# A change to a kernel

A Trainium2 kernel in Tile. Each change is traced through the code before it is run; then its result is given, and at the end why.

## The inputs

From the reference program:

~~~python
D_MODEL = 1024
BATCH = 1
SEQ = 256
DEPTH = 2
D_MIX = D_MODEL
DIFF_HEADS = 4
DIFF_HD = 32
DIL_HEADS = 4
DIL_HD = 64
DIL_PATTERNS = ((128, 1), (512, 4), (2048, 16))
MLA_HEADS = 4
MLA_Q_LORA = 384
MLA_KV_LORA = 128
MLA_NOPE = 64
MLA_ROPE = 32
MLA_V = 64
ROPE_THETA = 10000.0
SWA_HEADS = 4
SWA_KV_HEADS = 2
SWA_HD = 64
SWA_WINDOW = 128
Q_BLOCK = 128
BAND_BLOCK = 128
D_FF = 2816
N_EXPERTS = 8
TOP_K = 2
D_FF_EXPERT = 3584
MOE_BLOCK = 256
RMS_EPS = 1e-6
NEG_INF = -1e30
N_ALIBI = DIFF_HEADS + DIL_HEADS + SWA_HEADS
IN_WIDTHS = (
    DIFF_HEADS * 2 * DIFF_HD, DIFF_HEADS * 2 * DIFF_HD, DIFF_HEADS * 2 * DIFF_HD,
    DIL_HEADS * DIL_HD, DIL_HEADS * DIL_HD, DIL_HEADS * DIL_HD,
    MLA_Q_LORA, MLA_KV_LORA, MLA_ROPE,
    SWA_HEADS * SWA_HD, SWA_KV_HEADS * SWA_HD, SWA_KV_HEADS * SWA_HD,
)
IN_COLS = 2592
kernel_name = 'hybrid_parallel_heads_diff_dilated_mla_swa_moe'
_drawn_inputs = setup_inputs
def setup_inputs(seed: int = 0) -> dict:
    key = jax.random.key(seed)
    ks = jax.random.split(key, 24)
    n_dense = (DEPTH + 1) // 2
    n_moe = DEPTH // 2
    nrm = lambda k, shape, sc: jax.random.normal(k, shape, jnp.float32) * sc
    gain = lambda k, shape: 1.0 + 0.02 * jax.random.normal(k, shape, jnp.float32)
    return {
        'x': nrm(ks[0], (BATCH, SEQ, D_MODEL), 1.0),
        'attn_norm': gain(ks[1], (DEPTH, D_MODEL)),
        'w_in': nrm(ks[2], (DEPTH, D_MODEL, IN_COLS), D_MODEL ** -0.5),
        'w_out': nrm(ks[3], (DEPTH, D_MIX, D_MODEL), D_MIX ** -0.5),
        'diff_lambda': nrm(ks[4], (DEPTH, 4, DIFF_HD), 0.1),
        'diff_subln': gain(ks[5], (DEPTH, 2 * DIFF_HD)),
        'mla_q_norm': gain(ks[6], (DEPTH, MLA_Q_LORA)),
        'mla_w_uq': nrm(ks[7], (DEPTH, MLA_Q_LORA, MLA_HEADS * (MLA_NOPE + MLA_ROPE)), MLA_Q_LORA ** -0.5),
        'mla_kv_norm': gain(ks[8], (DEPTH, MLA_KV_LORA)),
        'mla_w_ukv': nrm(ks[9], (DEPTH, MLA_KV_LORA, MLA_HEADS * (MLA_NOPE + MLA_V)), MLA_KV_LORA ** -0.5),
        'swa_sinks': nrm(ks[10], (DEPTH, SWA_HEADS), 0.5),
        'ffn_norm': gain(ks[11], (DEPTH, D_MODEL)),
        'ffn_w1': nrm(ks[12], (n_dense, D_MODEL, D_FF), D_MODEL ** -0.5),
        'ffn_w3': nrm(ks[13], (n_dense, D_MODEL, D_FF), D_MODEL ** -0.5),
        'ffn_w2': nrm(ks[14], (n_dense, D_FF, D_MODEL), D_FF ** -0.5),
        'moe_router': nrm(ks[15], (n_moe, D_MODEL, N_EXPERTS), D_MODEL ** -0.5),
        'moe_w1': nrm(ks[16], (n_moe, N_EXPERTS, D_MODEL, D_FF_EXPERT), D_MODEL ** -0.5),
        'moe_w3': nrm(ks[17], (n_moe, N_EXPERTS, D_MODEL, D_FF_EXPERT), D_MODEL ** -0.5),
        'moe_w2': nrm(ks[18], (n_moe, N_EXPERTS, D_FF_EXPERT, D_MODEL), D_FF_EXPERT ** -0.5),
        'final_norm': gain(ks[19], (D_MODEL,)),
    }
def setup_inputs(seed=0):
    import zlib
    import numpy as np
    out = dict(_drawn_inputs(seed))
    spreads = {}
    factors = {'mla_q_norm': 8.0, 'mla_kv_norm': 2.954, 'final_norm': 2.841}
    for name, (base, spread) in spreads.items():
        noise = np.random.default_rng([zlib.crc32(name.encode()), seed]).standard_normal(out[name].shape)
        drawn = base * np.exp(spread * noise) if base else spread * noise
        out[name] = jnp.asarray(drawn.astype(out[name].dtype))
    for name, factor in factors.items():
        out[name] = (out[name] * factor).astype(out[name].dtype)
    return out
~~~

## The kernel

This version passes the check below. Parts that the changes do not touch are left out, as marked.

~~~python
import math
from contextlib import ExitStack
import numpy as np
import concourse.bass as bass
import concourse.tile as tile
from concourse import mybir
from concourse._compat import with_exitstack
import concourse._compat as _compat
def _quiet(msg, *args, **kwargs):
    pass
_compat.warn_once_per_call_stack = _quiet
_compat.log.warn_once_per_call_stack = _quiet
# ... lines 13 to 24 left out
S = 256
D = 1024
KC = 8
# ... lines 28 to 30 left out
FE = 3584
NJ = FE // 512
EPS = 1e-6
NEG = -1e30
UNIT = 2048
PIECE = 1024
WARM = 12
RING = 512
ONCE = ("g1", "yy")
RETIRE = {1: "g1", 3: "yy"}
FAR = 4096.0
CFG = (9, 5, 4)
MAHEAD = 4
TAHEAD = 2
SMALL = 2
C_QA, C_KA, C_VA, C_QB, C_KB, C_VB, C_CQ, C_CKV, C_KPE, C_QD, C_KD, C_VD = (
    0, 256, 512, 768, 1024, 1280, 1536, 1920, 2048, 2080, 2336, 2464)
def _chunks(w, cols):
    k = w.shape[0] // 128
    return w.reshape(k, 128, w.shape[1])[:, :, cols].transpose(1, 0, 2)
KINDS = "dlms"
ORDER = ("""
    p0 i0 j0 p1 i1 j1 p2 i2 j2 i3 p3 j3 cq0 cq1 ac cq2 rs cq3 cq c2 dk0 set cn dq0 dq1 rr dk1 dq dk c0 va0 va1 va2
    c1 va3 va u1 u0 r1 d00 sq0 r0 vb0 d00 d01 sq1 t10 d00 t00 t01 x00 x01 lq0 sq x10 d01 d00 d00 d10 vb1 d01 d10 d11
    lq1 d01 d00 d01 d10 t11 lq d11 d11 vb lk0 m00 d10 x11 sk0 m00 d11 d01 d10 d01 m00 d11 lk1 m10 d10 m00 lk d11 sk
    m01 d11 m11 m10 m10 m01 m10 m00 m01 m01 m11 s00 d11 m01 m11 s01 m10 d11 d01 m11 s00 m11 s00 d01 s00 s11 m01 m11
    wd1 m01 m11 s00 s01 s01 l00 s01 l00 l10 s11 s10 wd0 s10 s10 s01 s11 wm0 s10 s10 l00 l01 s11 s11 s01 l01 l11 l00
    s11 wm1 s01 l11 s11 l11 l01 l10 l00 l01 l10 l10 l01 ws0 l11 l10 l11 l01 l11 l11 l01 ws1 z0 a0 z1 q0 a1 e0 a2 q1
    e1 a3 e2 q2 f0 e3 f1 h0 q3 h1 fr
""", """
    cq0 ac cq1 cq2 rs cq3 cq c2 dk0 rr cn dq0 dk1 set va0 c1 c0 dq1 dk va1 va2 va3 dq va u1 r1 u0 r0 d00 sq0 vb0 t00
    d00 d01 sq1 t01 x00 sq d00 t10 x01 lq0 d01 d10 d00 d01 x10 vb1 d00 d10 d11 d10 lq1 vb t11 d01 d00 d01 m00 d10
    sk0 lq d11 d11 m00 d01 lk0 d11 x11 d10 m10 sk d11 d01 lk1 d10 m00 lk m00 d11 m01 d11 m10 m11 m10 m00 m01 m01 m10
    m01 m11 s01 m01 d11 d11 s00 m11 m10 d01 m11 s00 m11 s00 d01 s11 s00 m01 m01 m11 wd1 s00 m11 s01 s01 s01 s11 l00
    s10 wd0 l00 s01 s10 s10 s11 s10 l01 wm0 s10 s11 l10 l01 l00 s01 s11 l00 l11 s01 s11 wm1 l11 l10 l01 l11 s11 l00
    l01 l01 l10 l10 l11 ws0 l10 l11 l01 l11 l11 l01 ws1 z0 a0 a1 q0 e0 z1 a2 q1 q2 e1 a3 e2 e3 f0 f1 h0 q3 fr h1
""")
LAST = "l"
def _pieces(l):
    out = []
    for tok in ORDER[l].split():
        if tok[:-1] in ("cq", "va", "vb", "dq", "dk", "lq", "lk", "sq", "sk", "z") or tok[0] == "w":
            out.append(tok)
        elif tok in ("u0", "u1") and "up0" not in out:
            out += ["up0", "up1"]
    return out
def _layer_units(l):
    units = []
    for tok in _pieces(l):
        if units and len(units[-1]) < 2 and tok[:2] != "cq":
            units[-1].append(tok)
        else:
            units.append([tok])
    return units
def _piece_size(tok):
    return {"va": 832, "up": 768 if tok == "up0" else 896}.get(tok[:2], 1024)
def _t1_units():
    units = []
    for l in range(2):
        units += [[_piece_size(t) for t in u] for u in _layer_units(l)]
        if l == 0:
            units += [[1024, 1024]] * (3 * NF0 // 2)
    return units
def _pack_t1(w_in, w_out, w_uq, w_ukv, w1, w3, w2):
    sizes = [n for u in _t1_units() for n in u]
    units = [sum(u) for u in _t1_units()]
    starts = np.cumsum([0] + [128 * u for u in units]).tolist()
    out = np.empty(starts[-1], np.float32)
    where = []
    for i, u in enumerate(_t1_units()):
        o = 0
        for n in u:
            where.append((i, o, n))
            o += n
    done = [0]
    def put(p):
        i, o, n = where[done[0]]
        assert p.size == 128 * n, (p.shape, n)
        out[starts[i]:starts[i + 1]].reshape(128, units[i])[:, o:o + n] = p.reshape(128, n)
        done[0] += 1
# ... lines 111 to 117 stand in the diff
        if k == "va":
            c = np.concatenate([r(C_KPE, C_KPE + 32), r(C_VA, C_VA + 256), r(C_VD, C_VD + 128)])
            return _chunks(w, c)[:, 2 * i:2 * i + 2]
        if k == "vb":
            return _chunks(w, r(C_VB, C_VB + 256))[:, 4 * i:4 * i + 4]
        if k == "up":
            q = _chunks(w_uq[l], r(384))
            return q[:, 0:2] if i == 0 else np.concatenate([q[:, 2], _chunks(w_ukv[l], r(512))[:, 0]], axis=1)
        if k in ("dq", "dk", "lq", "lk", "sk"):
            c = {"dq": C_QA, "dk": C_KA, "lq": C_QB, "lk": C_KB, "sk": C_KD}[k] + 128 * i
            return _chunks(w, r(c, c + 128))
        if k == "sq":
            c = C_QD + 64 * i
            return _chunks(w, np.concatenate([r(c, c + 64), r(c + 128, c + 192)]))
        if k == "z":
            g = KINDS.index(LAST)
            return wo[:, 2 * g:2 * g + 2, 512 * i:512 * i + 512]
        return wo[:, 2 * KINDS.index(k[1]) + i]
    for l in range(2):
        for u in _layer_units(l):
            for tok in u:
                put(piece(l, tok))
        if l == 0:
            w2c = w2[0].reshape(NF0, 128, D).transpose(1, 0, 2)
            for i in range(NF0 // 2 + 1):
                for f in (2 * i, 2 * i + 1):
                    if f < NF0:
                        put(_chunks(w1[0], r(128 * f, 128 * f + 128)))
                        put(_chunks(w3[0], r(128 * f, 128 * f + 128)))
                for f in (2 * i - 2, 2 * i - 1):
                    if f >= 0:
                        put(w2c[:, f])
    assert done[0] == len(sizes)
    return out
def _pack_moe(w1, w3, w2):
    out = np.empty((E, NJ, 3, 128, 4096), np.float32)
    for e in range(E):
        for j in range(NJ):
            c = slice(512 * j, 512 * j + 512)
            out[e, j, 0] = w1[e][:, c].reshape(KC, 128, 512).transpose(1, 0, 2).reshape(128, 4096)
            out[e, j, 1] = w3[e][:, c].reshape(KC, 128, 512).transpose(1, 0, 2).reshape(128, 4096)
            out[e, j, 2] = w2[e][c].reshape(4, 128, D).transpose(1, 0, 2).reshape(128, 4096)
    out[-1, -1, 2] = w2[-1][512 * (NJ - 1):].reshape(4, 128, 2, 512).transpose(1, 2, 0, 3).reshape(128, 4096)
    return out
N_ATT = 256 + 12 * 256 + 2 * 64
N_CST = 128 + 128 + 64 + 128 + 10
def _slopes():
    s = 2.0 ** (-8.0 * (np.arange(12) + 1) / 12)
    return s[0::3].astype(np.float32), s[1::3].astype(np.float32), s[2::3].astype(np.float32)
def _consts():
    p = np.arange(128)[:, None]
    c = np.arange(256)[None, :]
    dist = 128 + p - c
    causal = np.where(dist >= 0, 0.0, NEG)
    near = (dist >= 0) & (dist <= 127)
    cnt = (dist >= 0) * ((dist <= 128) * 1.0 + (dist % 4 == 0) + (dist % 16 == 0))
    logc = np.log(np.maximum(cnt, 1.0))
    sa, sb, sd = (s.astype(np.float64) for s in _slopes())
    bias = [np.where(dist >= 0, -s * dist, NEG) for s in sa]
    bias += [np.where(cnt > 0, logc - s * dist, NEG) for s in sb]
    bias += [np.where(near, -s * dist, NEG) for s in sd]
    inv = np.float32(10000.0) ** (-np.arange(0, 32, 2, dtype=np.float32) / np.float32(32))
    ang = np.arange(256, dtype=np.float32)[:, None] * inv[None, :].astype(np.float32)
    cos = np.cos(ang).astype(np.float32).reshape(2, 128, 16).transpose(1, 0, 2)
    sin = np.sin(ang).astype(np.float32).reshape(2, 128, 16).transpose(1, 0, 2)
    rope = np.concatenate([cos, cos, -sin, sin], axis=2).reshape(128, 128)
    att = np.concatenate([causal] + bias + [rope], axis=1).astype(np.float32)
    assert att.shape[1] == N_ATT
    q = np.arange(128)[None, :]
    low = np.broadcast_to((np.arange(8)[None, :] < np.arange(8)[:, None]).reshape(1, 64), (128, 64))
    ids = np.concatenate([p - FAR, p + 128 - FAR, np.broadcast_to(128 * np.arange(8)[None, :] + 1, (128, 8))], axis=1)
    cst = np.concatenate([p == q, np.broadcast_to(q, (128, 128)), low, p < q, ids], axis=1).astype(np.float32)
    assert cst.shape[1] == N_CST
    return att, cst
P_QKV, P_LAM, P_SUB, P_SINK, P_FIN, P_MOE, N_PAR = 0, 1024, 1280, 1408, 1416, 2440, 3464
class Stream:
    def __init__(self, nc, pools, units, ahead, slots):
        self.nc = nc
        self.h_pool, self.l_pool = pools
        self.units = units
        self.pieces = [(i, o, n) for i, (_, ns) in enumerate(units)
                       for o, n in zip(np.cumsum([0] + ns[:-1]).tolist(), ns)]
        self.ahead = ahead
        self.slots = list(slots)
        self.until, self.retired = {}, []
        self.n_raw = self.n_split = self.n_get = 0
        self.raw, self.hl = {}, {}
# ... lines 205 to 208 left out
    def cut(u, a, b):
        m = (a + b) // 2
        return [slice(a, m), slice(m, b)] if u == 0 else [slice(a, b)]
# ... lines 212 to 216 left out
        self.slots = [s for s in self.slots if self.until.get(s) != name]
    def widen(self, slots, name=""):
# ... lines 219 to 221 left out
    def load_to(self, u):
        while self.n_raw <= min(u, len(self.units) - 1) and self.slots:
# ... lines 224 to 226 left out
            for sl in self.cut(self.n_raw, 0, sum(ns)):
                self.nc.sync.dma_start(t[:, sl], ap[:, sl])
            self.raw[self.n_raw] = t, slot
            self.n_raw += 1
    def split_to(self, p):
        nc = self.nc
        while self.n_split <= min(p, len(self.pieces) - 1):
# ... lines 234 to 238 left out
            for sl in self.cut(i, 0, n):
                nc.scalar.activation(h[:, sl], raw[:, sl], AF.Copy)
                nc.vector.tensor_sub(l[:, sl], raw[:, sl], h[:, sl].bitcast(F32))
# ... lines 242 to 258 left out
def trunk(ctx, tc, a, out, stop=None):
# ... lines 260 to 262 left out
    rawp = ctx.enter_context(tc.tile_pool(name="rawp", bufs=RAW, reuse_waits="tile"))
# ... lines 264 to 268 left out
    big = ctx.enter_context(tc.tile_pool(name="big", bufs=1, side="right", reuse_waits="tile"))
# ... lines 270 to 272 left out
        return rawp.tile([128, UNIT], F32, name="raw")
    def big_slot(tag):
        return lambda: big.tile([128, UNIT], F32, name="raw", tag=tag)
# ... lines 276 to 298 left out
    ps = psx.enter_context(tc.tile_pool(name="ps", bufs=1, space=PSUM, reuse_waits="tile"))
# ... lines 300 to 303 left out
        p = ps.tile([128, 512], F32, name="C")
# ... lines 305 to 312 left out
    for i in range(4):
        for sl in st.cut(i, 2 * i, 2 * i + 2):
            nc.sync.dma_start(xT[:, sl], a["xT"][:, sl])
# ... lines 316 to 338 left out
    def small_setup():
        lam_s = trp.tile([128, 2, 2, 32], F32, name="lam_s", tag="sqx")
        for l in range(2):
            for m in range(2):
                dve.tensor_mul(lam_s[:, l, m, :], lam_v[:, l, 2 * m, :], lam_v[:, l, 2 * m + 1, :])
            dve.tensor_scalar(subln[:, l, :], sub_v[:, l, :], 1.0 - lam_init[l], None, op0=ALU.mult)
# ... lines 345 to 349 left out
        dve.tensor_scalar(neg_sink, sink_v, -1.0, None, op0=ALU.mult)
    def rsqrt(ss, n, cols):
# ... lines 352 to 355 left out
        for i, v in enumerate(ns):
            dve.tensor_scalar(m[:, w * i:w * i + w], ss[:, w * i:w * i + w], 1.0 / v, EPS, op0=ALU.mult, op1=ALU.add)
# ... lines 358 to 363 left out
    def split_evac(h, l, src):
        act.activation(h, src, AF.Copy)
        dve.tensor_sub(l, src, h.bitcast(F32))
# ... lines 367 to 373 left out
    def residual(b, bank):
        c2 = slice(2 * b, 2 * b + 2)
        dve.tensor_add(xT[:, c2], bank.rearrange("p (c t) -> p c t", c=2), xT[:, c2])
    def enter(g, b):
        for i in (2 * b, 2 * b + 1):
            act.activation(xh[:, i], xT[:, i], AF.Copy, scale=gains[:, g, i:i + 1])
            dve.scalar_tensor_tensor(xl[:, i], xT[:, i], gains[:, g, i:i + 1], xh[:, i].bitcast(F32),
                                     op0=ALU.mult, op1=ALU.subtract)
# ... lines 382 to 391 left out
    def rstd_col(bank):
# ... lines 393 to 396 left out
        return rsqrt(p[:, 0:2], D, 2)
    def rstd_row(bank, rs):
        p = bank()
        for t in range(2):
            pe.transpose(p[:, 128 * t:128 * t + 128], rs[:, t:t + 1].to_broadcast([128, 128]), ident)
# ... lines 402 to 404 left out
    def accumulate(acc, wh, wl, rh, rl, kcs, chunks, first, last):
        for c in chunks:
            for i, (h, lo) in enumerate(zip(rh, rl)):
                o = acc[c // 2][:, 256 * (c % 2):256 * (c % 2) + 256]
                wsl = (slice(None), i, slice(128 * (c - chunks[0]), 128 * (c - chunks[0]) + 128))
# ... lines 410 to 430 left out
    def layer(l):
        at = ExitStack()
        ap = at.enter_context(tc.tile_pool(name=f"att{l}", bufs=1, side="right", reuse_waits="tile"))
        asm = at.enter_context(tc.tile_pool(name=f"asm{l}", bufs=1, side="right", reuse_waits="tile"))
        acc, b3, pob = bankA, bankB, bankC
        ac = ap.tile([128, N_ATT], F32, name="ac")
        causal = ac[:, 0:256]
        table = ac[:, 256:3328].rearrange("p (h k) -> p h k", h=12)
        rope = ac[:, 3328:3456].rearrange("p (t k) -> p t k", t=2)
        gm = ap.tile([128, 512], F32, name="gm", tag="pT", bufs=2)
# ... lines 441 to 458 left out
        def proj_T(name, scale=1.0, n_tiles=2):
# ... lines 460 to 470 left out
            def done():
                d = ap.tile([128, 2, 256], F32, name=name, tag="qk", bufs=4)
                dve.scalar_tensor_tensor(d[:, :n_tiles],
                                         box[0][:, :256 * n_tiles].rearrange("p (i t) -> p i t", t=256), scale,
                                         Rrow[:, None, :].to_broadcast([128, n_tiles, S]), op0=ALU.mult, op1=ALU.mult)
# ... lines 476 to 482 left out
        def c_squares():
            rs = v["rs"]
            v["c"], v["rc"] = [], []
            for t, p in enumerate(v["cq"]):
                c = ap.tile([128, 512], F32, name="cqn", tag="e", bufs=3)
                ss = asm.tile([128, 2], F32, name="mss", bufs=2)
# ... lines 489 to 493 left out
        def c_norm():
            rs = v["rs"]
            for t, p in enumerate(v["cq"]):
                r, c = v["rc"][t], v["c"][t]
                dve.tensor_scalar(r[:, 0:2], r[:, 0:2], rs[:, t:t + 1], None, op0=ALU.mult)
                dve.scalar_tensor_tensor(c[:, :384], p[:, :384], r[:, 0:1], gm[:, :384], op0=ALU.mult, op1=ALU.mult)
                dve.scalar_tensor_tensor(c[:, 384:], p[:, 384:], r[:, 1:2], gm[:, 384:], op0=ALU.mult, op1=ALU.mult)
        def done_va(outs):
            v["kpe"], v["va"], v["vd"] = [], [], []
            for t, p in enumerate(outs):
# ... lines 504 to 507 left out
                v["vd"].append(kv[:, 288:416])
        def done_vb(outs):
            v["vb"] = []
            for t, p in enumerate(outs):
                vb = ap.tile([128, 256], F32, name="vb", bufs=2)
                act.activation(vb, p, AF.Copy, scale=v["rs"][:, t:t + 1])
                v["vb"].append(vb)
        def lat(t):
# ... lines 516 to 518 left out
            ch = ap.tile([128, 4, 128], F32R, name="cTh", tag="pT", bufs=2)
            cl = ap.tile([128, 4, 128], F32R, name="cTl", tag="s", bufs=2)
            split_evac(ch, cl, p.rearrange("p (c t) -> p c t", c=4))
            v["cT", t] = ch, cl
        def bc(x, n=4):
            return x[:, None, :].to_broadcast([128, n, x.shape[-1]])
        def up(t):
            if "upw" not in v:
                v["upw"] = st.get(), st.get()
                v["vm"], v["mqk"] = {}, {}
# ... lines 529 to 537 left out
        def rotary(t):
# ... lines 539 to 541 left out
            v_ = ap.tile([128, 4, 64], F32, name="vm", bufs=2)
# ... lines 543 to 559 left out
            v["vm"][t] = v_.rearrange("p h d -> p (h d)")
            v["mqk"][t] = q_, k_
        def up_T(t, i):
# ... lines 563 to 566 left out
            for hh in range(4):
                pe.transpose(p[:96, 128 * hh:128 * hh + 128], v["mqk"][t][i][:, hh, :], ident)
# ... lines 569 to 572 left out
                           p[:96].rearrange("p (h t) -> p h t", h=4), AF.Copy, scale=(96 ** -0.5, 1.0)[i])
        oT_h = big.tile([128, KC, S], F32R, name="oTh", tag="oTh")
        oT_l = big.tile([128, KC, S], F32R, name="oTl", tag="oTl")
        po = []
        def w_out(g, k):
            first = not po
            if first:
                po.extend(acc() for b in range(4))
            h, lo = st.get()
            accumulate(po, h[:, None, :], lo[:, None, :], [oT_h[:, k]], [oT_l[:, k]], [k], range(KC), first, False)
        def w_last(c):
            g = KINDS.index(LAST)
            h, lo = (w.rearrange("p (k n) -> p k n", n=512) for w in st.get())
            accumulate(po, h, lo, [oT_h[:, 2 * g], oT_h[:, 2 * g + 1]], [oT_l[:, 2 * g], oT_l[:, 2 * g + 1]],
                       [2 * g, 2 * g + 1], range(4 * c, 4 * c + 4), False, True)
        for b in range(4):
            parts[f"i{b}"] = lambda b=b: enter(0, b)
            parts[f"p{b}"] = lambda b=b: st.split_to(b)
            parts[f"j{b}"] = lambda b=b: squares(b)
        proj_nat("cq", 2, 512, lambda outs: v.update(cq=outs))
        parts["rs"] = set_rs
        parts["rr"] = lambda: rstd_row(b3, v["rs"])
        parts["c2"] = c_squares
        parts["cn"] = c_norm
        parts["ac"] = lambda: nc.sync.dma_start(ac, a["att"])
        parts["set"] = small_setup
        proj_T("dq", 32 ** -0.5)
        proj_T("dk")
        proj_nat("va", 2, 416, done_va)
        for t in range(2):
            parts[f"c{t}"] = lambda t=t: lat(t)
            parts[f"u{t}"] = lambda t=t: up(t)
            parts[f"r{t}"] = lambda t=t: rotary(t)
            for i in range(2):
                parts[f"t{t}{i}"] = lambda t=t, i=i: up_T(t, i)
                parts[f"x{t}{i}"] = lambda t=t, i=i: up_evac(t, i)
        proj_T("sq", 0.125)
        proj_T("sk", n_tiles=1)
        proj_nat("vb", 4, 256, done_vb)
        proj_T("lq", 0.125)
        proj_T("lk")
        for g, kind in enumerate(KINDS):
            for i in range(2):
                parts[f"w{kind}{i}"] = lambda g=g, i=i: w_out(g, 2 * g + i)
        for c in range(2):
            parts[f"z{c}"] = lambda c=c: w_last(c)
        for b in range(4):
            parts[f"a{b}"] = lambda b=b: residual(b, po[b])
            parts[f"e{b}"] = lambda b=b: enter(2, b)
            parts[f"q{b}"] = lambda b=b: squares(b)
        for i in range(2):
            parts[f"f{i}"] = lambda i=i: gate_up(i, 0)
            parts[f"h{i}"] = lambda i=i: gate_up(i, 1)
        parts["fr"] = lambda: first_gu.append(rstd_col(pob))
        def soft(bank, w, bias, den, init):
            s = ap.tile([128, 512], F32, name="s", tag="s", bufs=2)
            e = ap.tile([128, 512], F32, name="e", tag="e", bufs=3)
            nm = asm.tile([128, 2], F32, name="nm", bufs=4)
            for i in range(2):
                sl = slice(i * w, i * w + w)
                dve.tensor_tensor_reduce(s[:, sl], bank[:, sl], bias(i), -1.0, init(i), ALU.add, ALU.min,
                                         nm[:, i:i + 1])
            def exp():
                for i in range(2):
                    sl = slice(i * w, i * w + w)
                    act.activation(e[:, sl], s[:, sl], AF.Exp, bias=nm[:, i:i + 1], scale=-1.0,
                                   accum_out=den[:, i:i + 1])
            return e[:, :2 * w].rearrange("p (i k) -> p i k", i=2), nm, exp
        def transposed(ev, kb):
            n = 2 * kb
            p = b3()
            for i in range(n):
                pe.transpose(p[:, 128 * i:128 * i + 128],
                             ev[:, i // kb, 128 * (i % kb):128 * (i % kb) + 128], ident)
            yield
            d = ap.tile([128, 512], F32, name="pT", tag="pT", bufs=2)
            act.activation(d[:, :128 * n], p[:, :128 * n], AF.Copy)
            return d[:, :128 * n].rearrange("p (i b q) -> p i b q", i=2, b=kb)
        def values(out, pT, hh, t, vals, vsl):
            for i, h in enumerate(hh):
# ... lines 653 to 658 stand in the diff
                pe.transpose(p[:, 128 * c:128 * c + 128], on[:, 128 * c:128 * c + 128], ident)
            yield
            sl = (slice(None), slice(2 * g, 2 * g + 2), slice(128 * t, 128 * t + 128))
            split_evac(oT_h[sl], oT_l[sl], p[:, :256].rearrange("p (c t) -> p c t", c=2))
        def h4(x):
# ... lines 664 to 669 stand in the diff
        def attend(g, t, b, score, vals, vsl, heads, bias, sinks=False):
            w = 128 * (t + 1)
            hs = heads[b]
            hh = range(4)[hs]
            bank = b3()
            for i, h in enumerate(hh):
                score(bank[:, i * w:(i + 1) * w], h, t, w)
            d = asm.tile([128, 4], F32, name="dn", bufs=4)
            ev, nm, exp = soft(bank, w, lambda i: bias(hh[i])[:, 256 - w:], d,
                          lambda i: neg_sink[:, l, hh[i]:hh[i] + 1] if sinks else 3e38)
            yield
            exp()
            if sinks:
# ... lines 683 to 704 stand in the diff
            hh = range(4)[odd_even[b]]
            pr = []
            for m in range(2):
                bank = b3()
                for i, h in enumerate(hh):
                    r0 = 64 * (h % 2) + 32 * m
                    pe.matmul(bank[:, i * w:(i + 1) * w], tok(qa[r0:r0 + 32, h // 2], t),
                              ka[r0:r0 + 32, h // 2, :w], start=True, stop=True, tile_position=(r0, 0))
                d = asm.tile([128, 4], F32, name="dn", bufs=4)
                ev, _, exp = soft(bank, w, lambda i: table[:, hh[i], 256 - w:], d, lambda i: 3e38)
                pr.append((ev, d, exp))
            yield
            for _, _, exp in pr:
                exp()
            yield
            (e1, d1, _), (e2, d2, _) = pr
            dve.reciprocal(d1[:, 0:2], d1[:, 0:2])
            dve.reciprocal(d2[:, 0:2], d2[:, 0:2])
            dve.tensor_scalar(d2[:, 0:2], d2[:, 0:2], neg_lam[:, l:l + 1], None, op0=ALU.mult)
            for i in range(2):
                dve.tensor_scalar(e2[:, i], e2[:, i], d2[:, i:i + 1], None, op0=ALU.mult)
                dve.scalar_tensor_tensor(e1[:, i], e1[:, i], d1[:, i:i + 1], e2[:, i], op0=ALU.mult, op1=ALU.add)
            yield
            pT = yield from transposed(e1, t + 1)
            if b == 0:
                held[0, t] = pob()
            out = held[0, t]
            yield
            values(out, pT, hh, t, v["va"], head)
            if b == 0:
                return
            on = ap.tile([128, 256], F32, name="on", bufs=2)
            sq = ap.tile([128, 256], F32, name="sqd")
            ss = asm.tile([128, 4], F32, name="dss", bufs=2)
            act.activation(on, out[:, :256], AF.Copy)
            act.activation(sq, on, AF.Square)
            yield
            dve.tensor_reduce(ss, h4(sq), AX, ALU.add)
            r = rsqrt(ss, 64, 4)
            dve.tensor_mul(h4(on), h4(on), subln[:, l, None, :].to_broadcast([128, 4, 64]))
            dve.tensor_mul(h4(on), h4(on), r[:, 0:4, None].to_broadcast([128, 4, 64]))
            yield
            yield from finish(0, t, on)
        def s_dil(o, h, t, w):
            r0 = 64 * (h % 2)
            pe.matmul(o, tok(v["lq"][r0:r0 + 64, h // 2], t), v["lk"][r0:r0 + 64, h // 2, :w], start=True, stop=True)
        def s_mla(o, h, t, w):
            pe.matmul(o, tok(v["mqT"][:, h], t), v["mkT"][:, h, :w], start=True, stop=True)
        def s_swa(o, h, t, w):
            r0 = 64 * (h // 2)
            pe.matmul(o, tok(v["sq"][r0:r0 + 64, h % 2], t), v["sk"][r0:r0 + 64, 0, :w], start=True, stop=True)
        def unit(g, t, b):
# ... lines 757 to 766 stand in the diff
        last_x = max(i for i, k in enumerate(order) if k in ("lk1", "lq1", "vb1", "sq1", "sk0", "va3"))
        last_m = max(i for i, k in enumerate(order) if k[0] == "m") + 1
        for i, k in enumerate(order):
            if l == 1 and i == last_x + 1:
                st.widen([big_slot("xh"), big_slot("xl")])
            if l == 1 and i == last_m:
                st.widen([big_slot("mqk")])
            if k in parts:
                if l == 0 or k != "set" and k[0] not in "eqfh":
                    parts[k]()
            else:
                if k not in alive:
                    alive[k] = unit(KINDS.index(k[0]), int(k[1]), int(k[2]))
                next(alive[k], None)
        at.close()
    def ffn0():
        with tc.tile_pool(name="ffn", bufs=1, side="right", reuse_waits="tile") as fp:
            mm = bankB
            rt = fp.tile([128, KC, E], F32, name="rt")
            tri = fp.tile([128, 202], F32, name="tri")
            nc.sync.dma_start(rt, a["router"])
            nc.sync.dma_start(tri, a["cst"][:, 256:458])
            dve.tensor_mul(rg, rt, gains[:, 3, :, None].to_broadcast([128, KC, E]))
            dve.tensor_copy(trib, tri[:, 64:192])
            dve.tensor_copy(ids, tri[:, 192:202])
            dve.tensor_copy(lowb, tri[:, 0:64].rearrange("p (e j) -> p e j", e=E))
            py = [bankA() for b in range(4)]
            hid = {}
            def g1(f):
                p = first_gu[0] if f == 0 else mm()
                for i in range(2) if f else ():
                    h, lo = st.get()
                    hv, lv = (w.rearrange("p (k n) -> p k n", n=128) for w in (h, lo))
                    o = p[:, 256 * i:256 * i + 256]
                    for k in range(KC):
                        pe.matmul(o, hv[:, k], xh[:, k], start=k == 0, stop=False)
                        pe.matmul(o, hv[:, k], xl[:, k], start=False, stop=False)
                        pe.matmul(o, lv[:, k], xh[:, k], start=False, stop=k == KC - 1)
                if f == 0:
                    return p
                if f == 1:
                    rstd_row(bankC, first_gu[-1])
                    gated(0, first_gu[0])
                gated(f, p)
            def gated(f, p):
                gu = fp.tile([128, 2, S], F32, name="gu", bufs=2)
                sg = fp.tile([128, S], F32, name="sg", bufs=2)
                th = fp.tile([128, S], F32R, name="th", bufs=4)
                tl = fp.tile([128, S], F32R, name="tl", bufs=4)
                dve.tensor_mul(gu, p.rearrange("p (i t) -> p i t", i=2), Rrow[:, None, :].to_broadcast([128, 2, S]))
                act.activation(sg, gu[:, 0], AF.Silu)
                dve.tensor_mul(sg, gu[:, 1], sg)
                act.activation(th, sg, AF.Copy)
                dve.tensor_sub(tl, sg, th.bitcast(F32))
                hid[f] = (th, tl)
            def g2(f):
                h, lo = st.get()
                th, tl = hid.pop(f)
                accumulate(py, h[:, None, :], lo[:, None, :], [th], [tl], [f], range(KC), f == 0, f == NF0 - 1)
            for i in range(NF0 // 2 + 1):
                if stop == "s0" and i == 2:
                    return
                for f in (2 * i, 2 * i + 1):
                    if f < NF0:
                        g1(f)
                for f in (2 * i - 2, 2 * i - 1):
                    if f >= 0:
                        g2(f)
            for b in range(4):
                residual(b, py[b])
                enter(1, b)
                squares(b)
    def moe():
        tr.close()
        mp = ctx.enter_context(tc.tile_pool(name="moe", bufs=1, reuse_waits="tile"))
        ms = ctx.enter_context(tc.tile_pool(name="moes", bufs=1, reuse_waits="tile"))
        dram = ctx.enter_context(tc.tile_pool(name="dram", bufs=1, space=bass.MemoryType.DRAM))
        x_rows = dram.tile([S, D], F32, name="x_rows")
        y_rows = dram.tile([(E - 1) * 128, D], F32, name="y_rows")
        def mp_slot(tag):
            return lambda: mp.tile([128, UNIT], F32, name="raw", tag=tag)
# ... lines 848 to 852 left out
        row = mp.tile([128, D], F32, name="row")
        nc.sync.dma_start(row, bcast(P_MOE, D))
        nat = [[bankA() for q in range(2)] for t in range(2)]
        xx = mp.tile([128, 2, D], F32, name="xx")
# ... lines 857 to 878 left out
        le = lg[:, :, :, None].to_broadcast(b4)
        lj = lg[:, :, None, :].to_broadcast(b4)
# ... lines 881 to 883 left out
        dve.tensor_mul(eq_, eq_, lowb[:, None].to_broadcast(b4))
# ... lines 885 to 890 left out
        all_ones = onesb.to_broadcast([128, 128])
# ... lines 892 to 900 left out
        def onehot(e):
            s = []
            for t in range(2):
                o = mp.tile([128, 128], F32, name="oh", bufs=4)
                dve.tensor_scalar(o, iota, pos[:, t, e:e + 1], mask[:, t, e:e + 1],
                                  op0=ALU.is_equal, op1=ALU.mult)
# ... lines 907 to 915 left out
        rs = rsqrt(ss, D, 2)
# ... lines 917 to 923 left out
        def x_out(t):
            xg = mp.tile([128, D], F32, name="xg")
# ... lines 926 to 928 left out
        def gates():
            for t in range(2):
                dve.tensor_scalar(lg[:, t], lg[:, t], rs[:, t:t + 1], None, op0=ALU.mult)
            gm = ms.tile([128, 2, 2], F32, name="gmx")
            dve.tensor_reduce(gm[:, 0], lg, AX, ALU.max)
            dve.tensor_tensor(gate, lg, gm[:, 0, :, None].to_broadcast([128, 2, E]), op=ALU.subtract)
# ... lines 935 to 937 left out
            dve.reciprocal(gm[:, 1], gm[:, 1])
            dve.tensor_tensor(gate, gate, gm[:, 1, :, None].to_broadcast([128, 2, E]), op=ALU.mult)
# ... lines 940 to 942 left out
        def places():
# ... lines 944 to 946 left out
            dve.tensor_tensor(w[0], pos[:, :, :n], ids[:, None, 2:2 + n].to_broadcast([128, 2, n]), op=ALU.add)
            dve.tensor_scalar(w[1], pos[:, :, :n], -0.5, None, op0=ALU.is_gt)
            dve.scalar_tensor_tensor(w[1], pos[:, :, :n], 127.5, w[1], op0=ALU.is_lt, op1=ALU.mult)
            for r in range(2):
                dve.scalar_tensor_tensor(w[2], rank[:, :, :n], float(r), w[1], op0=ALU.is_equal, op1=ALU.mult)
# ... lines 952 to 957 left out
            dve.tensor_scalar(far, sm, 0.5, FAR, op0=ALU.is_lt, op1=ALU.mult)
            dve.scalar_tensor_tensor(take, sm, -1.0, far, op0=ALU.add, op1=ALU.add)
        psx.close()
        ps = ctx.enter_context(tc.tile_pool(name="psm", bufs=1, space=PSUM, reuse_waits="tile"))
# ... lines 962 to 966 left out
        class Final:
# ... lines 968 to 971 left out
            def part(self, c, src):
                if c == 0:
                    both = mp.tile([128, 2, D], F32, name="g", tag=f"g{(E - 1) % 2}")
                    self.y = [both[:, t] for t in range(2)]
                sl = slice(512 * c, 512 * c + 512)
# ... lines 977 to 980 left out
                for t in range(2):
                    i, o = slice(2 * c + t, 2 * c + t + 1), slice(t, t + 1)
                    if c == 0:
                        dve.tensor_scalar(m[:, o], self.ss[:, i], 1.0 / D, EPS, op0=ALU.mult, op1=ALU.add)
                    else:
                        dve.scalar_tensor_tensor(m[:, i], self.ss[:, i], 1.0 / D, m[:, o], op0=ALU.mult, op1=ALU.add)
                        pool.tensor_tensor(m[:, o], m[:, i], half[:, o], op=ALU.pow)
                    dve.tensor_mul(y[t][:, sl], src[t], self.row[:, sl])
                if c == 1:
                    for t in range(2):
                        act.activation(y[t][:, :384], y[t][:, :384], AF.Copy, scale=m[:, t:t + 1])
                        dve.tensor_scalar(y[t][:, 384:], y[t][:, 384:], m[:, t:t + 1], None, op0=ALU.mult)
                        nc.sync.dma_start(out[128 * t:128 * t + 128], y[t])
        class Slots:
# ... lines 995 to 1000 left out
            def gather(self, ks, bank):
                p = bank()
                for c, k in enumerate(ks):
# ... lines 1004 to 1007 left out
            def gathered(self, ks):
                for half in range(2):
                    for c, k in enumerate(ks):
# ... lines 1011 to 1013 left out
                        else:
                            dve.scalar_tensor_tensor(self.gl[:, k], o, g, self.gh[:, k].bitcast(F32),
                                                     op0=ALU.mult, op1=ALU.subtract)
# ... lines 1017 to 1028 left out
            def fetch(self):
                self.xg = mp.tile([128, D], F32, name="xg")
# ... lines 1031 to 1038 left out
            def turned(self, q):
                if q == 0:
                    self.place()
                split_evac(self.gh[:, 4 * q:4 * q + 4], self.gl[:, 4 * q:4 * q + 4],
# ... lines 1043 to 1050 left out
        def experts(half, st):
# ... lines 1052 to 1062 left out
            def hidden(e, j):
# ... lines 1064 to 1067 left out
                def evac():
# ... lines 1069 to 1074 left out
                    split_evac(th, tl, p.rearrange("p (c t) -> p c t", c=4))
                    TT[e, j] = th, tl
                st.defer(1, evac)
            def g1(e, j, first, second):
# ... lines 1079 to 1083 left out
                def gated():
                    hd = mp.tile([128, 512], F32, name="hd")
                    dve.scalar_tensor_tensor(hd, pu, G[e].rsl, sg, op0=ALU.mult, op1=ALU.mult)
                    HT[e, j] = hd
                st.defer(1, gated)
            def g2(e, j, extra):
                if j == 0:
                    Y[e] = [mm(), mm()]
                for i in range(4):
                    h, lo = st.get()
                    th, tl = TT[e, j]
                    for s in range(2):
                        c, k = (i // 2, 2 * (i % 2) + s) if (e, j) == steps[-1] else (s, i)
                        sl = slice(512 * s, 512 * s + 512)
                        mm3(Y[e][c], th[:, k], tl[:, k], h[:, sl], lo[:, sl], j + k == 0, j == NJ - 1 and k == 3)
                    for fn in extra.get(i, ()):
                        fn()
                if j == NJ - 1 and e < E - 1:
                    ys = mp.tile([128, D], F32, name="yy")
# ... lines 1103 to 1113 left out
            def collect():
                for t in range(2):
                    yg.append(big.tile([128, 2, D], F32, name="yg", tag=("oTh", "oTl")[t]))
# ... lines 1117 to 1121 left out
            def add(t, r):
                dve.scalar_tensor_tensor(x[t], yg[t][:, r], share[:, r, t:t + 1], x[t], op0=ALU.mult, op1=ALU.add)
# ... lines 1124 to 1142 left out
            for i, (e, j) in enumerate(steps):
# ... lines 1144 to 1150 left out
                if (e, j) == (E - 1, 0):
                    final_row = mp.tile([128, D], F32, name="row")
                    nc.sync.dma_start(final_row, bcast(P_FIN, D))
# ... lines 1154 to 1181 left out
            yy = mp.tile([128, 2, D], F32R, name="yy")
            yh, yl = yy[:, 0], yy[:, 1]
            YS[E - 1] = yh, yl
            def half_in(c):
                st.split_to(len(st.pieces) - 1)
                sl = slice(512 * c, 512 * c + 512)
                act.activation(yh[:, sl], Y[E - 1][c], AF.Copy, scale=G[E - 1].share)
                dve.scalar_tensor_tensor(yl[:, sl], Y[E - 1][c], G[E - 1].share, yh[:, sl].bitcast(F32),
                                         op0=ALU.mult, op1=ALU.subtract)
            def half_out(c):
                sl = slice(512 * c, 512 * c + 512)
                p = [(tp, acc)[c]() for t in range(2)]
                if c:
                    for t in range(2):
                        pe.matmul(p[t], ident, x[t][:, sl], start=True, stop=False)
                for v, first in ((yh, c == 0), (yl, False)):
                    for t in range(2):
                        pe.matmul(p[t], tok(G[E - 1].sT, t), v[:, sl], start=first, stop=v is yl)
                if c == 0:
                    for t in range(2):
                        dve.tensor_add(x[t][:, sl], p[t], x[t][:, sl])
                st.flush()
                fin.part(c, p if c else [v[:, sl] for v in x])
# ... lines 1205 to 1239 left out
_NAMES = ['x', 'attn_norm', 'w_in', 'w_out', 'diff_lambda', 'diff_subln', 'mla_q_norm', 'mla_w_uq', 'mla_kv_norm',
          'mla_w_ukv', 'swa_sinks', 'ffn_norm', 'ffn_w1', 'ffn_w3', 'ffn_w2', 'moe_router', 'moe_w1', 'moe_w3',
          'moe_w2', 'final_norm']
def host_arrays(v):
# ... lines 1244 to 1247 left out
    par[P_LAM:P_LAM + 256] = v['diff_lambda'].reshape(-1)
    par[P_SUB:P_SUB + 128] = v['diff_subln'].reshape(-1)
    par[P_SINK:P_SINK + 8] = v['swa_sinks'].reshape(-1)
    par[P_FIN:P_FIN + D] = v['final_norm']
    par[P_MOE:P_MOE + D] = v['ffn_norm'][1]
    gains = np.concatenate([v['attn_norm'], v['ffn_norm']], axis=0)
    att, cst = _consts()
    return {
        "xT": np.ascontiguousarray(v['x'].reshape(S, KC, 128).transpose(2, 1, 0)),
        "gains": np.ascontiguousarray(gains.reshape(4, KC, 128).transpose(2, 0, 1)),
        "wt1": _pack_t1(v['w_in'], v['w_out'], v['mla_w_uq'], v['mla_w_ukv'], v['ffn_w1'], v['ffn_w3'], v['ffn_w2']),
        "wmoe": _pack_moe(v['moe_w1'][0], v['moe_w3'][0], v['moe_w2'][0]),
        "router": np.ascontiguousarray(v['moe_router'][0].reshape(KC, 128, E).transpose(1, 0, 2)),
# ... lines 1261 to 1264 left out
def kernel(**inputs):
    import concourse.bacc as _bacc
    from concourse.bass_utils import run_bass_kernel_spmd as _run
# ... lines 1268 to 1271 left out
    out = nc.dram_tensor("out", (S, D), F32, kind="ExternalOutput").ap()
# ... lines 1273 to 1275 left out
    return r.results[0]["out"].reshape(1, S, D)
~~~

## The check

Each version is built for the chip and then run in the instruction-level simulator with its race detector on. The run must end, and the outputs must be finite and agree with the reference within bounds. A version can fail by a data race, a semaphore race, a deadlock, NaN or inf, wrong values, a read of memory that it has not written, or a refusal by the build. The simulator fills memory that was never written with NaN and refuses most reads of bytes that still belong to an earlier tile. Tile gives a tile its slot at its first write; tiles of one tag take their slots in the order in which the code first writes them, while other ready work may be reordered; a deadlock over slots is found when the kernel is built. The race detector takes semaphore waits and drains, with what follows from them, as order. Queue order serves between TensorE's matmuls and transposes, except in the row-tile case below; on another engine it does not order a compute instruction's write after an earlier compute instruction's read, whatever the distance. It also counts as data races, when nothing orders them, two engines on one PSUM bank and 32-partition quadrant, reads included; two matmuls from different row tiles of one tiling mode into one bank and quadrant; and two Pool instructions in which different Q7 cores both read or both write the same 16 partitions, the cores being counted from each operand's start partition. A wait on an engine's compute instruction covers its earlier compute instructions. Most reads of SBUF or PSUM bytes last written under another tensor's name are refused, padding included.

## Change 1, to the kernel above

~~~diff
--- before.py
+++ after.py
@@ -111,7 +111,7 @@
     r = np.arange
     def piece(l, tok):
         w = w_in[l]
-        wo = w_out[l].reshape(8, 128, D).transpose(1, 0, 2)
+        wo = w_out[l].reshape(16, 64, D)[[*range(12), 12, 14, 13, 15]].reshape(8, 128, D).transpose(1, 0, 2)
         k, i = tok[:-1], int(tok[-1])
         if k == "cq":
             return _chunks(w, r(C_CQ, C_CQ + 512))[:, 2 * i:2 * i + 2]
@@ -653,6 +653,11 @@
                 for kb in range(t + 1):
                     pe.matmul(out[:, 64 * h:64 * h + 64], pT[:, i, kb, :], vals[kb][:, vsl(h)],
                               start=kb == 0, stop=kb == t)
+        def values_T(out, pT, hh, t, vals, pair):
+            for i, h in enumerate(hh):
+                for kb in range(t + 1):
+                    pe.matmul(out[:, 128 * h:128 * h + 128], vals[kb][:, pair(h)], pT[:, i, kb, :],
+                              start=kb == 0, stop=kb == t)
         def finish(g, t, on):
             p = b3()
             for c in range(2):
@@ -664,6 +669,8 @@
             return x.rearrange("p (h d) -> p h d", h=4)
         def head(h):
             return slice(64 * h, 64 * h + 64)
+        def two(h):
+            return slice(128 * (h // 2), 128 * (h // 2) + 128)
         odd_even = (slice(0, 4, 2), slice(1, 4, 2))
         in_order = (slice(0, 2), slice(2, 4))
         held = {}
@@ -683,22 +690,26 @@
                 dve.tensor_tensor(d[:, 2:4], sink_v[:, l, hs], nm, op=ALU.add)
                 act.activation(d[:, 2:4], d[:, 2:4], AF.Exp)
             yield
+            if sinks:
+                dve.tensor_add(d[:, 0:2], d[:, 0:2], d[:, 2:4])
+            dve.reciprocal(d[:, 0:2], d[:, 0:2])
+            for i in range(2):
+                dve.tensor_scalar(ev[:, i], ev[:, i], d[:, i:i + 1], None, op0=ALU.mult)
             pT = yield from transposed(ev, t + 1)
             if b == 0:
-                den = asm.tile([128, 4], F32, name="den", bufs=3)
-                held[g, t] = den, pob()
-            den, out = held[g, t]
-            if sinks:
-                dve.tensor_add(d[:, 0:2], d[:, 0:2], d[:, 2:4])
-            dve.reciprocal(den[:, hs], d[:, 0:2])
+                held[g, t] = pob()
+            out = held[g, t]
             yield
-            values(out, pT, hh, t, vals(), vsl)
+            values_T(out, pT, hh, t, vals(), vsl)
             if b == 0:
                 return
-            on = ap.tile([128, 256], F32, name="on", bufs=2)
-            dve.tensor_mul(h4(on), h4(out[:, :256]), den[:, :, None].to_broadcast([128, 4, 64]))
-            yield
-            yield from finish(g, t, on)
+            o4 = out.rearrange("p (c j t) -> p c j t", c=2, j=2)
+            if sinks:
+                o4 = out.rearrange("p (j c t) -> p c j t", c=2, j=2)
+            for j in range(2):
+                own = slice(64 * j, 64 * j + 64)
+                sl = (own, slice(2 * g, 2 * g + 2), slice(128 * t, 128 * t + 128))
+                split_evac(oT_h[sl], oT_l[sl], o4[own, :, j])
         def diff(t, b):
             qa, ka = v["dq"], v["dk"]
             w = 128 * (t + 1)
@@ -757,10 +768,10 @@
             if g == 0:
                 return diff(t, b)
             if g == 1:
-                return attend(1, t, b, s_dil, lambda: v["vb"], head, odd_even, lambda h: table[:, 4 + h])
+                return attend(1, t, b, s_dil, lambda: v["vb"], two, odd_even, lambda h: table[:, 4 + h])
             if g == 2:
-                return attend(2, t, b, s_mla, lambda: v["vm"], head, in_order, lambda h: causal)
-            return attend(3, t, b, s_swa, lambda: v["vd"], lambda h: head(h // 2), in_order,
+                return attend(2, t, b, s_mla, lambda: v["vm"], two, in_order, lambda h: causal)
+            return attend(3, t, b, s_swa, lambda: v["vd"], lambda h: slice(0, 128), in_order,
                           lambda h: table[:, 8 + h], sinks=True)
         alive = {}
         order = ORDER[l].split()
~~~

### Trace

1. The hunks, in order.
   - `wo` on the host: 64-row blocks of `w_out` are permuted, 12, 14, 13, 15 for the last four.
   - `values_T` is new: it writes `out[:, 128*h:128*h+128]`, with V as the stationary operand and `pT` as the moving one.
   - `two(h)` is new: columns of a head pair.
   - `attend`: normalisation moves to `ev` (tag "e"). The "den" tile and the `on` / `finish` path leave, and two `split_evac` calls per (g, t) read `pob()`'s bank and write 64 partitions of `oT_h` / `oT_l`.
   - `unit`: new `vsl` arguments for groups 1, 2 and 3.

2. Does the product come out transposed as intended? The Trainium skill's TensorE page gives a matmul as `lhsT.T @ rhs`. With `vals[kb][:, pair(h)]` as [128 keys, 128 columns] and `pT[:, i, kb, :]` as [128 keys, 128 queries], the result is [128 columns, 128 queries]. For t=0 kb runs over 0 only; for t=1 kb=0 starts and kb=1 stops. Contraction is over keys on both sides. The orientation holds.

3. Which rows belong to which head for g=1 and g=2? `two(0)=two(1)=0:128` and `two(2)=two(3)=128:256`. Head h=2c+j has its own 64 columns at rows 64j. Output columns start at 128h, so `"p (c j t) -> p c j t"` finds head 2c+j at [c, j]. `o4[own, :, j]` is [64, 2, 128], written to `oT_h[64j:64j+64, 2g:2g+2, ...]`. In the natural order head h sits in chunk h//2 at partition 64(h%2). Head 3 has c=1, j=1: chunk 2g+1, partitions 64 to 127. These groups need no weight permutation, and list entries 0 to 11 are the identity.

4. Group 3 shares KV heads. `v["vd"]` is `kv[:, 288:416]`, exactly 128 columns, and the slice is 0:128. The old slice was `head(h // 2)`, so head h owns rows 64(h//2), and h=2j+c. `"p (j c t) -> p c j t"` puts head 2j+c at [c, j]. Chunk 6 then holds heads 0 and 2, chunk 7 heads 1 and 3. The host list gives chunk 6 blocks 12, 14 and chunk 7 blocks 13, 15. KINDS "dlms" makes g=3 rows 12 to 15. The pairing matches, and `ws0`, `ws1` read `wo[:, 6]` and `wo[:, 7]`.

5. Is the PSUM tile large enough? `p = ps.tile([128, 512], F32, name="C")` is 2 KiB per partition, one bank. Head 3 ends at column 512. The selectors are partly unprinted, but the rearranged width 2·2·128 equals the printed tile. One matmul writes 128 columns.

6. Could one head's `start` spoil another's sum? The PSUM page of the Trainium skill says `first_mm` clears bits over the whole bank and quadrants, not data. Each head's kb loop runs to its stop before the next head starts, and finished heads receive no further matmuls. Between b=0 and b=1 the same holds: for `l`, heads 0, 2 are complete, then 1, 3. Data of all four stays.

7. Does anything read unwritten PSUM? Every matmul covers 128 partitions and 128 columns, and four heads cover all 512. Evacuation occurs only for b=1. Calls needed: 1 `soft`, 2 `exp`, 3 normalise and transposes, 4 `pT` evacuation and `held`, 5 `values_T`. In layer 0, `l00`'s fifth token comes in "l10 l00 l01 l10 l10 l01", ahead of `l01`'s fifth, the last token of that run; `l00`'s fourth precedes `l01`'s fourth. For m, `m00`'s fifth token stands in "m10 m00 m01 m01", and `m01`'s fifth comes after "d11". Call numbers up to five are unchanged, so `held` is set before use.

8. The generator has two fewer yields for b=1. Does a later `next` break? `next(alive[k], None)` returns None on an exhausted generator. `oT` is written at call 5 instead of 7, therefore earlier relative to `wm0`, `ws0` and `z0`. `widen` positions depend on token indices only.

9. Is the denominator ready and correctly signed? `accum_out=den[:, i:i+1]` in `exp` writes `d[:, 0:1]` and `d[:, 1:2]`; for sinks `d[:, 2:4]` becomes exp(sink+nm) in call 2. Call 3 adds, takes the reciprocal, and scales `ev[:, i]` by `d[:, i:i+1]`. The partition of `ev` is the query, as is that of `d`, so scaling before the transpose is the right axis. `d` is one tile per unit, indexed by i rather than by h. The semaphores across ACT and DVE, and for the DVE read of the fresh reciprocal, come from Tile's tracking of these tiles.

10. In-place `tensor_scalar` on `ev`: could the split-port mode corrupt it? The VectorE page's warning concerns partial overlap; here input and output coincide exactly, element for element.

11. Operand legality of the new evacuation. ACT reads PSUM at partition 0 or 64 and writes SBUF at the same partitions. `dve.tensor_sub(l, src, h.bitcast(F32))` has one PSUM input and one SBUF input, so the single-PSUM-input rule holds and no two SBUF inputs start in different quadrants. `oT_h` and `oT_l` are F32R as before. The stationary V and moving `pT` are printed as F32 for `vb`, `vm` and `pT`; `kv`'s allocation is left out.

12. Do ACT and DVE collide in the bank? For j=0, DVE reads partitions 0 to 63 after ACT has written `h`. For j=1, ACT reads partitions 64 to 127 of the same bank, which is other quadrants. Even a simultaneous access there is no conflict by the PSUM page, and the same-bank dependency tracking serialises it anyway. The matmuls precede by data dependence.

13. Could the slots deadlock with DVE now in the exp-to-transpose path? Tag "e" has 3 slots. In the crowded layer 0 stretch, `d11` reaches its transposes at its fourth token, before `m10`'s second. `m10` goes from its second to its third token directly; `m01` and `m11` then hold one each. The printed counts stay within three. Tag "C" is freed directly by the evacuation, and the transposes of `finish` no longer need a bankB slot. "den" disappears, so SBUF shrinks.

14. Leftover references: `values`, `finish`, `h4` and `on` remain for `diff`, whose layout uses natural rows and `head`. `den` is not named in the new `attend`, and `two` is defined in `layer` ahead of use.

15. Weighing: the layout change is consistent on both sides, host and device. The riskiest new access is the 64-partition read `o4[own, :, j]` for group 3, closed by the block order 12, 14, 13, 15 together with the `(j c t)` view. The unprinted lines for `kv` and the bank selectors leave a small residue. The forecast is a pass.

Verdict before the run: it passes the check (chance of passing: 90 in 100).

### Result

The version passed the check. It also gave the right result on a Trainium2 chip.

## Why change 1 passed

A near version deadlocked:

~~~text
DeadlockException: Deadlock detected!
Tile raw_1337 (needed by I-1338, InstDMACopy from kernel.py::228) is waiting for a slot of tag 'raw' (without tag= or offset=, a tile's tag is its name) of pool 'rawp' (bufs=9); all of that tag's slots are held by raw_1067, raw_393, raw_470, raw_504, raw_551, raw_624, raw_722, raw_837, raw_961.
Tile C_1161 (needed by I-1205, InstMatmult from kernel.py::659) is waiting for a slot of tag 'C' (without tag= or offset=, a tile's tag is its name) of pool 'ps' (bufs=1); all of that tag's slots are held by C_1108.
If the tiles on a line above must be live at the same time, raise bufs= for their tag or give some of them another tag.
[cut]
~~~

From that version to this one:

~~~diff
--- before.py
+++ after.py
@@ -704,5 +704,4 @@
             if b == 0:
                 return
-            yield
             o4 = out.rearrange("p (c j t) -> p c j t", c=2, j=2)
             if sinks:
~~~

The easiest break is the single slot of tag "C": the message gives pool 'ps' `(bufs=1)`. `held[g, t] = pob()` runs in call 4, the first write is `values_T` in call 5. In the passing version call 5 with b=1 also issues the `split_evac` pairs, because no `yield` follows `if b == 0: return`. The last read of a bank therefore comes before any later token's first write.

Layer 0 of `ORDER` shows the first tight place: "d11 m01 m11 s01 m10" holds `m01`'s fifth token and then `m10`'s fifth. `m10` opens the next "C" tile there, after `m01` has issued its evacuation.

The near version's extra `yield` moved `m01`'s evacuation to its sixth token, in "s00 s11 m01 m11", after `m10`'s matmuls. Its message fits: C_1161, needed by a matmul, waits for a slot held by C_1108. That the pair is `m00`/`m01` against `m10`/`m11` is likely; the message does not name the units. It also lists raw_1337 waiting, and is cut; why the later evacuation could not be scheduled first is not shown. The rule, slot at first write in code order, comes from the stated check; the message adds that the tile is needed by the matmul at line 659, which by the diff's numbering is the `pe.matmul` of `values_T`.

The trace in hindsight. Step 13 touched the deciding point: "Tag "C" is freed directly by the evacuation". It did not compare `m01`'s evacuation with `m10`'s fifth token, which is where one `yield` likely deadlocks. Step 8 counted call 5 instead of 7 correctly, yet took the fewer yields only as a question of `next`, of `oT` and of `widen`.

The token counts in steps 7 and 13 recount correctly.

Step 5's selectors and step 11's `kv` rested on left-out lines. The pass settles those doubts for the check, and the chip's right result supports the layout of steps 2 to 4 and the denominator of step 9.

To carry over. When a yield is added or removed between a bank's last matmul and its evacuation in token-ordered generators, compare the token that issues the last read with the token that first writes the next tile of the same single-slot tag.
